# A change to a kernel

A Trainium2 kernel in Tile. Each change is traced through the code before it is run; then its result is given, and at the end why.

## The inputs

From the reference program:

~~~python
D_MODEL = 1024
BATCH = 1
SEQ = 1024
DEPTH = 2
DEC_BATCH = 8
DEC_SEQ = 8
PAST_LEN = 8192
PAGE_SIZE = 128
GM_WIDTH = 1024
GM_GROUPS = 8
GM_GROUP_CH = GM_WIDTH // GM_GROUPS
CHUNK = 128
HEAD_DIM = 64
HEADS_PER_GROUP = 8
DIL_CONFIGS = ((128, 1), (512, 4), (2048, 16))
N_DIL = 3
ATT_QKV_WIDTH = N_DIL * HEADS_PER_GROUP * HEAD_DIM
ATT_OUT_WIDTH = HEADS_PER_GROUP * HEAD_DIM
BAND = 128
ROPE_THETA = 10000.0
RMS_EPS = 1e-6
LN_EPS = 1e-5
NEG = -1e30
kernel_name = 'dilated_gmlp_hybrid_step'
_drawn_inputs = setup_inputs
def setup_inputs(seed: int = 0) -> dict:
    key = jax.random.key(seed)
    ks = jax.random.split(key, 24)
    f32 = jnp.float32
    def nrm(k, shape, scale):
        return scale * jax.random.normal(k, shape, f32)
    in_width = sum(_proj_sizes())
    cshape = lambda win: (DEPTH, DEC_BATCH, min(win, PAST_LEN), 2, HEADS_PER_GROUP, HEAD_DIM)
    return {
        'x_prompt': nrm(ks[0], (BATCH, SEQ, D_MODEL), 1.0),
        'x_sample': nrm(ks[1], (DEC_BATCH, DEC_SEQ, D_MODEL), 1.0),
        'cache_kv_w128': nrm(ks[2], cshape(128), 1.0),
        'cache_kv_w512': nrm(ks[3], cshape(512), 1.0),
        'cache_kv_w2048': nrm(ks[4], cshape(2048), 1.0),
        'c_prompt': nrm(ks[5], (BATCH, D_MODEL), 1.0),
        'c_sample': nrm(ks[6], (DEC_BATCH, D_MODEL), 1.0),
        'w_ada': nrm(ks[7], (DEPTH, D_MODEL, 3 * D_MODEL), 0.5 * D_MODEL ** -0.5),
        'b_ada': nrm(ks[8], (DEPTH, 3 * D_MODEL), 0.01),
        'norm_g': 1.0 + nrm(ks[9], (DEPTH, D_MODEL), 0.05),
        'w_in': nrm(ks[10], (DEPTH, D_MODEL, in_width), D_MODEL ** -0.5),
        'gm_ln_g': 1.0 + nrm(ks[11], (DEPTH, GM_WIDTH), 0.05),
        'gm_ln_b': nrm(ks[12], (DEPTH, GM_WIDTH), 0.02),
        'gm_ws': nrm(ks[13], (DEPTH, GM_GROUPS, CHUNK, CHUNK), CHUNK ** -0.5),
        'gm_bs': 1.0 + nrm(ks[14], (DEPTH, GM_GROUPS, CHUNK), 0.1),
        'w_gm_out': nrm(ks[15], (DEPTH, GM_WIDTH, D_MODEL), GM_WIDTH ** -0.5),
        'w_att_out': nrm(ks[16], (DEPTH, ATT_OUT_WIDTH, D_MODEL), ATT_OUT_WIDTH ** -0.5),
        'w_o': nrm(ks[17], (DEPTH, D_MODEL, D_MODEL), D_MODEL ** -0.5),
        'final_g': 1.0 + nrm(ks[18], (D_MODEL,), 0.05),
    }
def setup_inputs(seed=0):
    import zlib
    import numpy as np
    out = dict(_drawn_inputs(seed))
    spreads = {}
    factors = {'cache_kv_w128': 6.912,
     'cache_kv_w512': 6.9,
     'cache_kv_w2048': 7.074,
     'b_ada': 3.82,
     'gm_ln_b': 2.91,
     'gm_bs': 4.803}
    for name, (base, spread) in spreads.items():
        noise = np.random.default_rng([zlib.crc32(name.encode()), seed]).standard_normal(out[name].shape)
        drawn = base * np.exp(spread * noise) if base else spread * noise
        out[name] = __import__('jax').numpy.asarray(drawn.astype(out[name].dtype))
    for name, factor in factors.items():
        out[name] = (out[name] * factor).astype(out[name].dtype)
    return out
~~~

## The kernel

This version passes the check below. Parts that the changes do not touch are left out, as marked.

~~~python
from collections import deque
from contextlib import ExitStack
import numpy as np
import concourse.bass as bass
import concourse.tile as tile
from concourse import mybir
from concourse._compat import with_exitstack
import concourse._compat as _compat
def _quiet(msg, *args, **kwargs):
    pass
_compat.warn_once_per_call_stack = _quiet
_compat.log.warn_once_per_call_stack = _quiet
try:
    bass.log.warn_once_per_call_stack = _quiet
except Exception:
    pass
FT = mybir.dt.float32
FR = mybir.dt.float32r
AF = mybir.ActivationFunctionType
OP = mybir.AluOpType
AX = mybir.AxisListType
D = 1024
SEQ = 1024
NB = 8
NT = 8
SMP = NB * NT
T = SEQ + SMP
L = 2
PAST = 8192
RMS_EPS = 1e-6
LN_EPS = 1e-5
NEG = -1e30
P0 = (0, 384, 768)
PW = (384, 384, 320)
NP = 3
NSLOT = 21
SLOT = 1152
NH = 8
WARM = 0
XS = 6
RATE = (3.2, 2.8)
SHUF = [(x + 16) % 32 for x in range(32)]
C0 = {"u": 0, "v": 1024, "za": 2048, "q": 3072, "k": 4608, "val": 6144, "zb": 7680, "ga": 8192, "gb": 9216}
CONST = {}
def _col_time():
    c = np.arange(SEQ)
    return 16 * (c % 64) + c // 64
def _group_time(g):
    if g == 2:
        return _col_time()
    x = np.arange(SEQ)
    if g == 1:
        blk, q = x // 128, x % 128
        r4, b, m, i = blk // 2, blk % 2, q // 32, q % 32
        return 16 * (32 * b + i) + r4 + 4 * m
    b, q = x // 128, x % 128
    return 128 * b + 16 * (q % 8) + q // 8
def _head_dim_order():
    p = np.arange(64)
    a, w = p // 32, p % 32
    return (w // 16) * 32 + a * 16 + w % 16
def _chunk_order():
    q = np.arange(128)
    return 16 * (q % 8) + q // 8
def _constants():
    half = 32
    inv = (10000.0 ** (-np.arange(half, dtype=np.float64) / half)).astype(np.float32)
    pos = np.concatenate([_col_time(), np.tile(PAST + np.arange(NT), NB)]).astype(np.float32)
    ang = (inv[:, None] * pos[None, :]).astype(np.float64)
    d = np.tile(_head_dim_order(), 2)
    cos = np.cos(ang)[d % 32].astype(np.float32)
    sin = (np.sin(ang)[d % 32] * np.where(d < 32, -1.0, 1.0)[:, None]).astype(np.float32)
    rope = np.concatenate([cos, sin], axis=1)
    def mask(ok):
        return np.where(ok, 0.0, NEG).astype(np.float32)
    parts = {}
# ... lines 77 to 114 left out
    at, off = {}, 0
    for k, v in parts.items():
        at[k] = (off, v.shape[1])
        off += v.shape[1]
    return rope, np.concatenate(list(parts.values()), axis=1), at
ROPE, PACK, PACK_AT = _constants()
NPACK = PACK.shape[1]
# ... lines 122 to 137 left out
JOBS = _job_list()
def _job_columns(job):
    kind = job[0]
    if kind in ("val", "q", "k"):
        _, g, pr = job
        base = C0[kind] + g * 512 + pr * 128
        if kind == "val":
            return base + np.arange(128)
        d = _head_dim_order()
        return base + np.concatenate([d, 64 + d])
    return C0[kind] + job[1] * 128 + np.arange(128)
class Builder:
    def __init__(self, ctx, tc, a):
# ... lines 151 to 153 left out
        pool = lambda name, bufs, **k: ctx.enter_context(tc.tile_pool(name=name, bufs=bufs, **k))
# ... lines 155 to 159 left out
        self.psum = pool("psum", 1, space=bass.MemoryType.PSUM)
# ... lines 161 to 168 left out
    def nm(self, s):
        self.nname += 1
        return f"{s}{self.nname}"
    def slot(self, shape, dt=FT, name="s"):
        return self.spool.tile(shape, dt, name=self.nm(name), tag="slot")
    def half(self, shape=(128, 384), dt=FT, name="h"):
        return self.hpool.tile(list(shape), dt, name=self.nm(name), tag="half")
    def sm(self, shape, dt=FT, name="m", bufs=2):
        return self.small.tile(list(shape), dt, name=self.nm(name), tag=name, bufs=bufs)
    PB = {"pj": 3, "s": 2, "pt": 1, "o": 1, "mi": 1}
    def ps(self, tag):
        return self.psum.tile([128, 512], FT, name=self.nm("ps" + tag), tag=tag, bufs=self.PB[tag])
    def act(self, dt=FR):
        return self.apool.tile([128, 2, 8, 384], dt, name=self.nm("act"), tag="act")
    def triple(self, n, dt=FT, name="t3"):
        tiles = [self.slot([128, 3, 384], dt, name) for _ in range(-(-n // 3))]
        return [tiles[i // 3][:, i % 3, :] for i in range(n)]
    def pk(self, name):
        o, w = PACK_AT[name]
        return self.pack[:, o:o + w]
    def copy(self, out, in_):
        self.nc.scalar.activation(out, in_, AF.Copy)
    def split(self, hi, lo, src, eng=None):
        self.nc.scalar.activation(hi, src, AF.Copy)
        if eng == "both":
            m = src.shape[-1] // 2
            for e, c in ((self.nc.gpsimd, slice(m)), (self.nc.vector, slice(m, None))):
                e.tensor_tensor(lo[:, c], src[:, c], hi[:, c].bitcast(FT), op=OP.subtract)
        else:
            (eng or self.nc.vector).tensor_tensor(lo, src, hi.bitcast(FT), op=OP.subtract)
    def load(self, out, in_):
        self.nc.sync.dma_start(out, in_)
    def store(self, out, in_, delay=1):
        self.after(lambda: self.nc.sync.dma_start(out, in_), delay)
    def after(self, fn, delay=1):
        self.later.append([delay, fn])
    def run_later(self):
        keep, go = [], []
        for e in self.later:
            e[0] -= 1
            (go if e[0] <= 0 else keep).append(e)
        self.later = keep
        for e in go:
            e[1]()
    def flush_later(self):
        while self.later:
            self.run_later()
    def start_weights(self):
        a, seq = self.a, []
        for l in range(L):
            for j in range(len(JOBS)):
                seq.append(a["win"][l, j])
            for kind in ("B0", "A0", "B1", "O0", "A1", "B2", "O1", "A2", "O2"):
                if kind[0] == "B":
                    seq += [a["watt"][l, i] for i in range(4)]
                else:
                    w = a["wgm"] if kind[0] == "A" else a["wo"]
                    seq += [w[l, c] for c in range(8)]
        self.wseq, self.wraw, self.whl, self.wi = seq, {}, {}, 0
    def w_load(self, n):
        for i in range(self.wi, min(n, len(self.wseq))):
            if i not in self.wraw and i not in self.whl:
                t = self.slot([128, 1024], name="wraw")
                self.load(t, self.wseq[i])
                self.wraw[i] = t
    def w_split(self, i, eng=None):
        if i in self.wraw and i not in self.whl:
            hi = self.slot([128, 1024], FR, "whi")
            lo = self.slot([128, 1024], FR, "wlo")
            self.split(hi, lo, self.wraw.pop(i), eng or self.nc.gpsimd)
            self.whl[i] = (hi, lo)
    def w_get(self, eng=None):
        i = self.wi
        self.w_load(i + 1)
        self.w_split(i, eng)
        r = self.whl.pop(i)
        self.wi += 1
        return r
    def w_ahead(self, eng=None, n=1):
        for i in range(n):
            self.w_split(self.wi + i, eng)
        self.w_load(self.wi + n + 1)
    def half_stream(self, seq, depth=2, ahead=2, engs=(None,)):
        raws = {}
        def raw(i):
            if i < len(seq):
                n = seq[i].shape[-1]
                raws[i] = self.slot([128, n], name="craw")
                self.load(raws[i], seq[i])
        for i in range(ahead):
            raw(i)
        ready = deque()
        n = 0
        for i in range(len(seq)):
            t = raws.pop(i)
            for o in range(0, t.shape[-1], 512):
                hl = self.slot([128, 2, 512], FR, "chl")
                self.split(hl[:, 0], hl[:, 1], t[:, o:o + 512], engs[n % len(engs)])
                n += 1
                if o + 512 == t.shape[-1]:
                    raw(i + ahead)
                ready.append(hl)
                if len(ready) > depth:
                    hl = ready.popleft()
                    yield hl[:, 0], hl[:, 1]
        while ready:
            hl = ready.popleft()
            yield hl[:, 0], hl[:, 1]
    def scores2(self, l):
        nc, a = self.nc, self.a
        sc2 = self.slot([128, 1024], name="sc2")
        self.sc2 = sc2[:, 0:512].rearrange("p (a b) -> p a b", b=128)
        self.swork = sc2[:, 512:1024]
        tiles = {}
        def raw(i):
            if i < 64:
                t = tiles[i] = self.slot([128, 2, 512], name="kq")
                self.load(t[:, 0], a["kc2"][l, i // 8, i % 8])
                q = self.q2_d[l]
                self.load(t[:, 1], bass.AP(tensor=q.tensor, offset=q.offset + i * 512, ap=[[0, 128], [1, 512]]))
        def reduce(i):
            b, r = i // 8, i % 8
            o = self.sc2[:, b // 2, 64 * (b % 2) + 4 * r:64 * (b % 2) + 64]
            pst = list(o.ap[0])[0]
            o = bass.AP(tensor=o.tensor, offset=o.offset, ap=[[pst, 128], [32, 2], [1, 4]])
            nc.vector.tensor_reduce(o, tiles.pop(i)[:, 0].rearrange("p (q h d) -> p q h d", q=2, h=4), axis=AX.X, op=OP.add)
            self.g2_rows = (i + 1) // 8
        raw(0)
# ... lines 297 to 305 left out
    def bg_step(self):
        for q in (self.bgq, self.urgent):
            if q:
                if next(q[0], StopIteration) is StopIteration:
                    q.popleft()
                return True
        return False
    def attending(self):
        return self.att or any(self.pipe)
    def tick(self, n, rate):
        if n == 1:
            self.g2_advance()
        if n >= 1:
            if self.side and next(self.side[0], StopIteration) is StopIteration:
                self.side.popleft()
        if n == 0 and self.attending():
# ... lines 322 to 325 left out
            if self.att:
                self.att_parts(*self.att[0], "q")
        elif n == 1:
            if self.pipe[1]:
                self.att_b(*self.pipe[1])
            if self.att:
                self.att_parts(*self.att[0], "k")
        elif n == 2 and self.pipe[2]:
            self.att_c(*self.pipe[2])
        if self.attending() or self.side:
# ... lines 336 to 341 left out
    def drain(self, more):
        n = 0
        while more():
            self.run_later()
            for i in range(3):
                self.tick(i, 1)
            n += 1
            if n > 3000:
                raise RuntimeError("background work is missing")
        return n
    def hurry(self):
        while self.urgent:
            yield from self.urgent.popleft()
    def idle(self, n):
        yield from self.hurry()
        for _ in range(n):
            yield
    def g2_advance(self):
        if self.g2 is not None and next(self.g2, StopIteration) is StopIteration:
            self.g2 = None
    def busy(self):
        return self.attending() or self.side or self.bgq or self.urgent or self.later or self.g2
    def setup(self):
        nc, a = self.nc, self.a
        self.credit = 0
        ct = self.cpool.tile([128, 8, 9], FT, name="ct")
        self.load(ct, a["cT"])
        self.pack = self.cpool.tile([128, NPACK], FT, name="pack")
        self.mh = self.cpool.tile([128, 4], FT, name="mh")
        nc.vector.memset(self.mh, -0.5)
        self.lnm = self.cpool.tile([128, 4], FT, name="lnm")
        th = self.half(name="cth")[:, :72]
        nc.scalar.activation(th, ct.rearrange("p a b -> p (a b)"), AF.Tanh, scale=0.5)
        sc = self.half(name="csc")[:, :72].rearrange("p (a b) -> p a b", b=9)
        nc.vector.scalar_tensor_tensor(sc, th.rearrange("p (a b) -> p a b", b=9), 1.0, ct, op0=OP.add, op1=OP.mult)
        nc.vector.tensor_scalar(sc, sc, 0.5, None, op0=OP.mult)
        self.chl = self.cpool.tile([128, 8, 18], FR, name="chl")
        self.split(self.chl[:, :, 0:9], self.chl[:, :, 9:18], sc)
        self.ng = self.cpool.tile([128, 3 * L + 1, 8], FT, name="ng")
        self.bada = self.cpool.tile([128, L, 24], FT, name="bada")
        d = lambda shape, name: self.dram.tile(list(shape), FT, name=name, tag=name)
# ... lines 383 to 393 left out
    def late_consts(self):
        a = self.a
        self.load(self.pack, a["pack"])
        self.load(self.ng, a["ngT"])
        self.load(self.bada, a["badaT"])
    def ada(self, l, parts, *how):
        nc = self.nc
        if l not in self.mods:
            m = {}
            m["mod"] = self.cpool.tile([128, 24, 10], FT, name=f"mod{l}", tag=f"mod{l}")
            m["gs"] = self.cpool.tile([128, 8, 9], FT, name=f"gs{l}", tag=f"gs{l}")
            m["gate"] = self.cpool.tile([128, 8, 9], FT, name=f"gate{l}", tag=f"gate{l}")
            self.mods[l] = m
        m = self.mods[l]
        mod = m["mod"]
        st = self.half_stream([self.a["wada"][l, n, kk] for n in parts for kk in range(4)], *how)
        for n in parts:
            ps = self.ps("mi")
            for k in range(8):
                hi, lo = next(st)
                mm = [(18, hi), (9, lo)]
                for w, t in (mm[::-1] if k == 7 else mm):
                    nc.tensor.matmul(ps[0:w, :], self.chl[:, k, 0:w], t, start=(k == 0 and w == 18),
                                     stop=(k == 7 and w == 18))
                yield
            rows = self.slot([128, 512], name="arow")[0:18]
            self.copy(rows, ps[0:18, :])
            yield
            ps = self.ps("mi")
            for j in range(4):
                nc.tensor.matmul(ps[:, j * 10:j * 10 + 10], rows[:, j * 128:j * 128 + 128], self.pk("sela")[0:18, :],
                                 start=True, stop=True)
            nc.vector.tensor_tensor(mod[:, 4 * n:4 * n + 4, :], ps[:, 0:40].rearrange("p (a b) -> p a b", b=10),
                                    self.bada[:, l, 4 * n:4 * n + 4].unsqueeze(2).to_broadcast([128, 4, 10]), op=OP.add)
            if n in (2, 3):
                c = slice(4 * n - 8, 4 * n - 4)
                nc.vector.scalar_tensor_tensor(m["gs"][:, c], mod[:, 4 * n:4 * n + 4, 0:9], 1.0,
                                               self.ng[:, l, c].unsqueeze(2).to_broadcast([128, 4, 9]),
                                               op0=OP.add, op1=OP.mult)
            if n == 5:
                nc.vector.tensor_scalar(m["gate"], mod[:, 16:24, 0:9], 0.25, None, op0=OP.mult)
            yield
    def sumsq(self, x, c, acc, p):
        nc, w = self.nc, PW[p]
        if c == 0:
            nc.scalar.activation(acc[:, :w], x[:, :w], AF.Square)
        else:
            sq = self.half(name="sq")
            nc.scalar.activation(sq[:, :w], x[:, :w], AF.Square)
            nc.vector.tensor_tensor(acc[:, :w], acc[:, :w], sq[:, :w], op=OP.add)
    def rstd(self, acc, p, tag="mi"):
        nc, w = self.nc, PW[p]
        tw = [128, 128, w - 256]
        ps = self.ps(tag)
        for j in range(3):
            nc.tensor.matmul(ps[0:tw[j], 2 * j:2 * j + 2], acc[:, 128 * j:128 * j + tw[j]], self.pk("ones"),
                             start=True, stop=True)
        r = self.sm([128, 4], name="rstd", bufs=3)
        for s, j0, j1 in (((slice(0, 128), 0, 3),) if tw[2] == 128 else ((slice(0, 128), 0, 2), (slice(0, tw[2]), 2, 3))):
            nc.vector.tensor_scalar(r[s, j0:j1], ps[s, 2 * j0:2 * j1:2], 1.0 / D, RMS_EPS, op0=OP.mult, op1=OP.add)
            nc.gpsimd.tensor_tensor(r[s, j0:j1], r[s, j0:j1], self.mh[s, j0:j1], op=OP.pow)
        return r
    def rstd_bc(self, r, p, tag="mi"):
        tw = [128, 128, PW[p] - 256]
        ps = self.ps(tag)
        ident = self.pk("ident")
        for j in range(3):
            s = slice(0, tw[j])
            self.nc.tensor.matmul(ps[:, 128 * j:128 * j + tw[j]], r[s, j:j + 1].to_broadcast([tw[j], 128]), ident[s, s],
                                  start=True, stop=True)
        return ps
    def make_h(self, l, p, x, rbc, h):
# ... lines 466 to 491 left out
    def move_x(self, x, dram, p, out=False):
        for c in range(0, 8, 3):
            n = min(3, 8 - c)
            tile_part = bass.AP(tensor=x[c].tensor, offset=0, ap=[[SLOT, 128], [384, n], [1, PW[p]]])
            dram_part = dram[:, c:c + n, :]
            self.load(*((dram_part, tile_part) if out else (tile_part, dram_part)))
    def warm_up(self, n):
        z = self.slot([128, 512], name="warm")
        self.nc.vector.memset(z, 0.0)
        ps = self.ps("pj")
        for _ in range(n):
            self.nc.tensor.matmul(ps, z[:, 0:128], z, start=True, stop=True)
# ... lines 504 to 508 left out
        def fetch(p):
            self.move_x(xs[p], self.a["xT"][:, :, P0[p]:P0[p] + PW[p]], p)
        def squares(p, c):
            if c == 0:
                accs[p] = self.half(name="acc")
            self.sumsq(xs[p][c], c, accs[p], p)
# ... lines 515 to 528 left out
        for _ in self.ada(0, (0, 2, 1, 3), 3, 4, (self.nc.gpsimd, None) * 10 + (None,) * 12):
# ... lines 530 to 538 left out
        ps = self.ps("pj")
# ... lines 540 to 553 left out
    def w_job(self, eng=None):
        return [t.rearrange("p (k c) -> p k c", c=128) for t in self.w_get(eng)]
# ... lines 556 to 589 left out
        for (o, x), (_, y) in zip(a1, a2):
# ... lines 591 to 596 left out
    def ev_q(self, l, job, p, ps, st):
        self.ev_rope(l, job, p, ps, st)
        if p == 2:
            t = self.cur["q"] = st["t"]
            if job[1] == 2:
                self.after(lambda: self.rows_out(t, self.q2_d[l][:, job[2] * 128:job[2] * 128 + 128]), 2)
    def ev_k(self, l, job, p, ps, st):
        self.ev_rope(l, job, p, ps, st)
        if p == 2:
            self.cur["k"] = st["t"]
            self.cur["st"] = self.sm([128, 32], name="ast", bufs=3)
            u, g = self.cur, job[1]
            self.after(lambda: self.att.extend((u, b) for b in range(8)), 2)
    def ev_val(self, l, job, p, ps, st):
        _, g, pr = job
# ... lines 612 to 623 left out
    def v_transposes(self, u, t, i):
        nc, ident = self.nc, self.pk("ident")
        if i < 2:
            ps = self.ps("mi")
            for j in range(4):
                b = 4 * i + j
                nc.tensor.transpose(ps[:, j * 128:j * 128 + 128], t[:, b * 128:b * 128 + 128], ident)
            self.split(u["v"][i][:, 0, :], u["v"][i][:, 1, :], ps)
        else:
            self.rows_out(t, self.vn_d[u["l"]][u["g"], :, u["pr"] * 128:u["pr"] * 128 + 128])
    def rows_out(self, t, dst):
        ps = self.ps("mi")
        self.nc.tensor.transpose(ps[0:64, 0:128], t[:, SEQ:T], self.pk("ident"))
        v = self.half(name="vnew")[0:64, 0:128]
        self.copy(v, ps[0:64, 0:128])
        self.store(dst, v)
    def nprev(self, g, b):
        return 0 if g == 2 else (b > 0 if g == 0 else b % 2)
# ... lines 642 to 665 left out
        q, k, st = u["q"], u["k"], u["st"]
# ... lines 667 to 676 left out
        mask = self.pk(f"mask{g}")
# ... lines 678 to 693 left out
        ps = self.ps("pt")
# ... lines 695 to 708 left out
        ps = self.ps("o")
# ... lines 710 to 742 left out
        ps = self.ps("mi")
        nc.tensor.transpose(ps[0:32, 0:128], u["st"], self.pk("ident"))
# ... lines 745 to 761 left out
    def combine(self, l, pr, n0):
# ... lines 763 to 766 left out
        self.load(r, bass.AP(tensor=d.tensor, offset=d.offset, ap=[[128, 16], [4096, 3], [2048, 2], [1, 128]]))
# ... lines 768 to 782 left out
        f = self.f_d[l][pr]
        self.store(bass.AP(tensor=f.tensor, offset=f.offset, ap=[[128, 16], [2048, 3], [1, 128]]), e)
        yield
        yield
        y = self.slot([128, SEQ], name="y")
        for c0 in (0, 384, 768):
            w = min(384, SEQ - c0)
            ft = self.slot([128, 3, 384], name="f")
            for g in range(3):
                self.load(ft[:, g, :w], bass.AP(tensor=f.tensor, offset=f.offset + g * 2048 + c0,
                                                ap=[[1024, 2], [0, 64], [1, w]]))
            yield
            for i, g in enumerate((2, 1, 0)):
# ... lines 796 to 798 left out
                else:
                    nc.vector.tensor_tensor(ft[:, g, :w], o, ft[:, g, :w], op=OP.mult)
                    nc.vector.tensor_tensor(y[:, c0:c0 + w], y[:, c0:c0 + w], ft[:, g, :w], op=OP.add)
            yield
        self.y[l, pr] = y
    def tanh_half(self, ps, w):
        th = self.half(name="th")[:, :w]
        self.nc.scalar.activation(th, ps, AF.Tanh, scale=0.5)
        return th
    def silu2(self, ps, w, name="z2"):
        th = self.tanh_half(ps, w)
        z = self.half(name=name)[:, :w]
        self.nc.vector.scalar_tensor_tensor(z, th, 1.0, ps, op0=OP.add, op1=OP.mult)
        return z
    def ev_zb(self, l, job, p, ps, st):
# ... lines 814 to 817 left out
        z = self.silu2(ps, w)
        wp = min(w, SEQ - P0[p])
        s = slice(P0[p], P0[p] + wp)
        self.nc.vector.tensor_tensor(y[:, s], y[:, s], z[:, :wp], op=OP.mult)
        if p == 2:
            self.nc.vector.tensor_copy(self.zbs[:, c, :], z[:, wp:w])
            self.store(self.yb_d[l][c][:, :SEQ], y)
            del self.y[l, c]
            if c == 3:
                del self.cos, self.sin, self.oacc, self.cur
    def ev_g(self, l, c, p, ps, i):
        th = self.tanh_half(ps, PW[p])
        self.store(self.gs_d[l][p][:, c, i, :], th)
    def ev_ga(self, l, job, p, ps, st):
        self.ev_g(l, job[1], p, ps, 0)
    def ev_gb(self, l, job, p, ps, st):
        self.ev_g(l, job[1], p, ps, 1)
    def ev_v(self, l, job, p, ps, st):
        c = job[1]
        if p == 0:
            self.sp[c] = self.slot([128, T], name="sp")
        for o, x in self.group_views(self.sp[c], ps, 0, p):
            self.nc.scalar.activation(o, x, AF.Gelu_apprx_tanh)
        if c == 7 and p == 2:
            self.urgent.append(self.gmlp(l))
    def gmlp(self, l):
        nc, a, ident = self.nc, self.a, self.pk("ident")
        lng, lnb = self.ng[:, L + 1 + l], self.ng[:, 2 * L + 1 + l]
        ones = self.pk("ones")
        sp = self.sp
        off = a["bsP"].offset + l * 1536
        for n in (8, 0, 1, 2, 3, 4, 5, 6, 7):
            if n == 8:
                wsb = self.slot([128, 2, 8, 64], name="wsb")
                wm, bs = wsb[0:64, 0], wsb[:, 1]
                self.load(wm, a["wmS"][l])
                self.load(bs, bass.AP(tensor=a["bsP"].tensor, offset=off + 1024, ap=[[0, 128], [1, 512]]))
            elif n == 0:
                wm = self.slot([128, 8, 128], name="wm")
                self.load(wm, a["wmT"][l])
                bs = self.slot([128, 8, 128], name="bs")
                self.load(bs, bass.AP(tensor=a["bsP"].tensor, offset=off, ap=[[0, 128], [1, 1024]]))
            if n in (8, 0):
                for _ in range(4):
                    yield
                w = 64 if n else 128
                r = slice(0, w)
                mask = self.pk("wsmask")[r] if n else self.pk("wmask")
                nc.vector.tensor_tensor(wm, wm, mask.unsqueeze(1).to_broadcast([w, 8, w]), op=OP.mult)
                yield
                yield
                per = 512 // w
                for i in range(8 // per):
                    ps = self.ps("s")
                    nc.tensor.matmul(ps, ones[r, 0:1].to_broadcast([w, 128]),
                                     wm[:, per * i:per * i + per].rearrange("p a b -> p (a b)"), start=True, stop=True)
                    for c in range(per):
                        o = bs[:, per * i + c]
                        nc.vector.scalar_tensor_tensor(o, ps[:, w * c:w * c + w], lnb[:, per * i + c:per * i + c + 1], o,
                                                       op0=OP.mult, op1=OP.add)
                yield
            rows, tok = (128, slice(128 * n, 128 * n + 128)) if n < 8 else (64, slice(SEQ, T))
            r = slice(0, rows)
            s = [self.ps("s") for _ in range(2)]
            for c in range(8):
                nc.tensor.transpose(s[c // 4][r, 128 * (c % 4):128 * (c % 4) + 128], sp[c][:, tok], ident)
            bn = self.sm([128, 2, 6], name="bn")
            mv = self.sm([128, 4], name="mv")
            for i in range(2):
                nc.vector.bn_stats(bn[r, i], s[i][r])
            nc.vector.bn_aggr(mv[r, 0:2], bn[r].rearrange("p a b -> p (a b)"))
            nc.vector.tensor_scalar(mv[r, 2:3], mv[r, 1:2], LN_EPS, None, op0=OP.add)
            nc.gpsimd.tensor_tensor(mv[r, 3:4], mv[r, 2:3], self.mh[r, 0:1], op=OP.pow)
            yield
            vn = self.slot([128, D], name="vn")
            for i in range(2):
                nc.vector.tensor_scalar(vn[r, 512 * i:512 * i + 512], s[i][r], mv[r, 0:1], mv[r, 3:4],
                                        op0=OP.subtract, op1=OP.mult)
            if n == 8:
                for i in range(2):
                    cs = slice(512 * i, 512 * i + 512)
                    g = self.slot([128, 2, 512], name="lng")
                    for e, x in enumerate((a["lng"], a["lnb"])):
                        self.load(g[r, e], bass.AP(tensor=x.tensor, offset=x.offset + l * D + 512 * i, ap=[[0, rows], [1, 512]]))
                    nc.vector.tensor_tensor(g[r, 0], g[r, 0], vn[r, cs], op=OP.mult)
                    nc.vector.tensor_tensor(g[r, 0], g[r, 0], g[r, 1], op=OP.add)
                    self.store(a["ogm"][l][:, cs], g[r, 0])
            yield
            yield
            o = [self.ps("pt"), self.ps("o")]
            for c in range(8):
                nc.tensor.matmul(o[c // 4][:, 128 * (c % 4):128 * (c % 4) + rows], vn[r, 128 * c:128 * c + 128],
                                 wm[:, c, :], start=True, stop=True)
            for c in range(8):
                nc.vector.scalar_tensor_tensor(sp[c][:, tok], o[c // 4][:, 128 * (c % 4):128 * (c % 4) + rows],
                                               lng[:, c:c + 1], bs[:, c],
                                               op0=OP.mult, op1=OP.add)
            yield
        self.gm_done = True
    def ev_za(self, l, job, p, ps, st):
        self.zz[p] = self.silu2(ps, PW[p], "zz")
    def ev_u(self, l, job, p, ps, st):
        nc, c, w = self.nc, job[1], PW[p]
        self.drain(lambda: not self.gm_done)
        gu = self.half(name="gu")[:, :w]
        nc.scalar.activation(gu, ps, AF.Gelu_apprx_tanh)
        nc.vector.tensor_tensor(gu, gu, self.zz.pop(p), op=OP.mult)
        for o, x in self.group_views(self.sp[c], gu, 0, p):
            nc.vector.tensor_tensor(x, x, o, op=OP.mult)
        self.store(self.ya_d[l][p][:, c, :], gu)
    def sample(self, l):
        nc, a, ident = self.nc, self.a, self.pk("ident")
        whole = self.apool.tile([128, 6144], FR, name=self.nm("qb"), tag="act")
        big = whole[:, 0:1792]
# ... lines 932 to 934 left out
        work = self.swork
        ysb = self.sm([64, 8, SMP], name="ysb", bufs=1)
        for t, d in ((qs, self.qs_d[l]), (kn, self.kn_d[l])):
            self.load(t, d.rearrange("c p t -> p c t"))
        nc.gpsimd.memset(whole[:, 0:1792].bitcast(FT), 0.0)
        nc.vector.memset(whole[:, 1792:3584].bitcast(FT), 0.0)
        pstep = list(big.ap[0])[0]
        def diag(off, ap, h2):
            v = big[64 * h2:64 * h2 + 64]
            return bass.AP(tensor=v.tensor, offset=v.offset + off, ap=[[pstep, 64]] + ap)
        seq = []
        for rg in range(4):
            for x in ("k", "v"):
                for b in (2 * rg, 2 * rg + 1):
                    if x == "v":
                        seq += [a["vc2"][l, b, i] for i in range(4)]
                    seq += [a[x + "c1"][l, b, i] for i in range(2)] + [a[x + "c0"][l, b]]
        st = self.half_stream(seq)
        rows = work[:, 0:408]
        yield from self.idle(10)
        for rg in range(4):
            for b2 in range(2):
                b = 2 * rg + b2
                cols = slice(8 * b, 8 * b + 8)
                for h2 in range(2):
                    for o, ap, src in self.q_places(qs, slice(64 * h2, 64 * h2 + 64), cols, h2):
                        hi, lo = diag(o, ap, h2), diag(o + 32, ap, h2)
                        self.copy(hi, src)
                        nc.vector.tensor_tensor(lo, src, hi.bitcast(FT), op=OP.subtract)
                knh = self.sm([128, 2, 12, 8], FR, name="knh", bufs=1)
                self.split(knh[:, 0], knh[:, 1], kn[:, :, cols])
                yield from self.idle(3)
                s = [self.ps("s") for _ in range(2)]
                for i in range(5):
                    hi, lo = next(st)
                    g = 1 if i < 4 else 0
                    base = 256 * i
                    for kt in range(4):
                        first = i in (0, 4) and kt % 2 == 0
                        last = kt % 2 == 1 and i in (3, 4)
                        c = slice(kt * 128, kt * 128 + 128)
                        mm = [(64, hi), (32, lo)]
                        for m, t in (mm[::-1] if last else mm):
                            nc.tensor.matmul(s[kt // 2][0:m, (g - 1) % 2 * 128:(g - 1) % 2 * 128 + 128],
# ... lines 979 to 989 left out
                for qd in range(2):
                    t = self.sm([32, 280], name="slo", bufs=1)
                    self.copy(t, s[qd][32:64, 0:280])
                    nc.vector.tensor_tensor(rows[64 * b2 + 32 * qd:64 * b2 + 32 * qd + 32, 0:280], s[qd][0:32, 0:280], t,
                                            op=OP.add)
                yield
                yield from self.hurry()
            while self.g2 is not None and self.g2_rows < 2 * rg + 2:
                self.g2_advance()
            pp = self.ps("mi")
            nc.tensor.transpose(pp[:, 0:128], self.sc2[:, rg], ident)
            self.copy(rows[:, 280:408], pp[:, 0:128])
            mx = self.sm([128, 4], name="smx")
            nc.vector.tensor_tensor_reduce(out=rows, in0=rows, in1=self.pk("smask"), scale=1.0, scalar=-3e38,
                                           op0=OP.add, op1=OP.max, accum_out=mx[:, 0:1])
            nc.vector.tensor_scalar(mx[:, 1:2], mx[:, 0:1], -0.125, None, op0=OP.mult)
            nc.scalar.activation(rows, rows, AF.Exp, bias=mx[:, 1:2], scale=0.125, accum_out=mx[:, 2:3])
            nc.vector.reciprocal(mx[:, 3:4], mx[:, 2:3])
            nc.vector.tensor_scalar(rows, rows, mx[:, 3:4], None, op0=OP.mult)
            yield from self.idle(4)
            pp = self.ps("mi")
            for g, o in ((0, 128), (1, 0), (2, 280)):
                nc.tensor.transpose(pp[:, 128 * g:128 * g + 128], rows[:, o:o + 128], ident)
            nc.tensor.transpose(pp[0:24, 384:512], rows[:, 256:280], ident)
            pn = self.half([128, 384], name="pn")
            nn = self.half([128, 384], name="pnn")
# ... lines 1016 to 1018 left out
            for b2 in range(2):
# ... lines 1020 to 1022 left out
                for g in range(3):
                    self.load(vraw[8 * g:8 * g + 8], self.vn_d[l][g, 8 * b:8 * b + 8, :])
                self.split(vw[:, 0], vw[:, 1], vraw)
                for o, src in self.p_places(pt2, pt1, pn, nn, b2):
                    hi, lo = o[0], o[1]
                    self.copy(hi, src)
                    nc.vector.tensor_tensor(lo, src, hi.bitcast(FT), op=OP.subtract)
                yield from self.idle(3)
                ob = self.ps("pt")
                for m, e in ((128, 0), (64, 1)):
# ... lines 1033 to 1063 left out
    def q_places(self, qs, pr, cols, h2):
        out = []
        for g in range(3):
            src = qs[pr, 4 * g:4 * g + 4, cols].rearrange("p (a b) t -> p a b t", b=2)
            out.append((1024 + 256 * g + h2, [[128, 2], [66, 2], [4, 8]], src))
            if g == 1:
                for f in range(2):
                    out.append((16 * f + h2, [[128, 2], [66, 2], [260, 4]], src[:, :, :, 4 * f:4 * f + 4]))
        return out
    def p_places(self, pt2, pt1, pn, nn, b2):
        out = []
        def at(t, off, ap, rows=128):
            pst = list(t.ap[0])[0]
            return [bass.AP(tensor=t.tensor, offset=t.offset + off + e, ap=[[pst, rows]] + ap) for e in (0, 64)]
        src = lambda g: pn[:, 128 * g + 64 * b2:128 * g + 64 * b2 + 64].rearrange("p (q t h) -> p q t h", q=2, h=4)
        out.append((at(pt2, 0, [[32, 2], [132, 8], [1, 4]]), src(2)))
        for f in range(2):
            out.append((at(pt1, 16 * f, [[32, 2], [132, 4], [1, 4]]), src(1)[:, :, 4 * f:4 * f + 4, :]))
        out.append((at(pt1, 512, [[1, 64]]), pn[:, 64 * b2:64 * b2 + 64]))
        out.append((at(pt1, 640, [[1, 64]], 24), nn[0:24, 64 * b2:64 * b2 + 64]))
        return out
    def prep(self, src, nk, p, hi, lo):
        for k0 in range(0, nk, 3):
            n = min(3, nk - k0)
            t = self.slot([128, 3, 384], name="prep")
            self.load(t[:, :n, :PW[p]], src(k0, n))
            yield
            for k in range(k0, k0 + n):
                self.split(hi[k][:, :PW[p]], lo[k][:, :PW[p]], t[:, k - k0, :PW[p]])
                yield
    def products(self, ps, w, ws, hs, nk):
        n = 0
        for k in range(nk):
            for a, b in ((0, 0), (0, 1), (1, 0)):
                self.nc.tensor.matmul(ps[:, :w], ws[a][:, k, :], hs[b][k][:, :w], start=(n == 0), stop=(n == 3 * nk - 1))
                n += 1
    def prep_b(self, l, p, yb):
        t = self.triple(8, FR, "ybh")
        yb[p] = (t[:4], t[4:])
        s = slice(P0[p], P0[p] + PW[p])
        yield from self.prep(lambda k0, n: self.yb_d[l][k0:k0 + n, :, s].rearrange("c p t -> p c t"), 4, p, *yb[p])
# ... lines 1105 to 1110 left out
        def step(n=1):
            self.run_later()
            for _ in range(n):
                if work and next(work[0], StopIteration) is StopIteration:
                    work.popleft()
        pend = {}
        def start(name, gen):
            def run():
                yield from gen
                del pend[name]
                yield
            pend[name] = True
            work.append(run())
        def need(name):
            while name in pend:
                step()
        def prep_a(p):
            t = self.act()
            ya[p] = [[t[:, e, k, :] for k in range(8)] for e in range(2)]
            yield from self.prep(lambda k0, n: self.ya_d[l][p][:, k0:k0 + n, :], 8, p, *ya[p])
        def gate_load(p, c, i, gt):
            if c < 8:
                n = min(3, 8 - c)
                t = self.slot([128, 3, 384], name="gt")
                self.load(t[:, :n, :PW[p]], self.gs_d[l][p][:, c:c + n, i, :])
                for j in range(n):
                    gt[c + j] = t[:, j, :PW[p]]
# ... lines 1138 to 1259 left out
    def run(self):
# ... lines 1261 to 1265 left out
        for l in range(L):
# ... lines 1267 to 1273 left out
            self.oacc = self.apool.tile([128, 6, SEQ], FT, name=self.nm("oacc"), tag="act")
# ... lines 1275 to 1310 left out
INS = ("xT", "cT", "pack", "rope", "ngT", "badaT", "wada", "win", "watt", "wgm", "wo", "lng", "lnb", "wmT", "wmS", "bsP",
       "kc2", "kc1", "kc0", "vc2", "vc1", "vc0")
OUTS = {"oy": (128, 8, T), "ok": (L, 3, 4, 128, T), "ov": (L, 3, 4, 128, T), "ogm": (L, SMP, D)}
@with_exitstack
def kernel_body(ctx: ExitStack, tc: tile.TileContext, aps):
    Builder(ctx, tc, aps).run()
def _layout(x_prompt, x_sample, cache_kv_w128, cache_kv_w512, cache_kv_w2048, c_prompt, c_sample, w_ada, b_ada, norm_g,
# ... lines 1318 to 1347 left out
    bs = f(gm_bs)
    o["bsP"] = cc(np.concatenate([bs[:, :, co].reshape(L, -1), np.tile(bs[:, :, :8], (1, 1, 8)).reshape(L, -1)], axis=1))
# ... lines 1350 to 1364 left out
def kernel(**inputs):
# ... lines 1366 to 1372 left out
    for name in INS:
        x = laid[name]
        arrays[f"in_{name}_dram"] = x
        aps[name] = nc.dram_tensor(f"in_{name}_dram", x.shape, _mybir.dt.from_np(x.dtype), kind="ExternalInput").ap()
    for name, shape in OUTS.items():
        aps[name] = nc.dram_tensor(f"out_{name}_dram", shape, FT, kind="ExternalOutput").ap()
# ... lines 1379 to 1399 left out
~~~

## The check

Each version is built for the chip and then run in the instruction-level simulator with its race detector on. The run must end, and the outputs must be finite and agree with the reference within bounds. A version can fail by a data race, a semaphore race, a deadlock, NaN or inf, wrong values, a read of memory that it has not written, or a refusal by the build. The simulator fills memory that was never written with NaN and refuses most reads of bytes that still belong to an earlier tile. Tile gives a tile its slot at its first write; tiles of one tag take their slots in the order in which the code first writes them, while other ready work may be reordered; a deadlock over slots is found when the kernel is built.

## Change 1, to the kernel above

~~~diff
--- before.py
+++ after.py
@@ -257,6 +257,7 @@
                 self.load(raws[i], seq[i])
         for i in range(ahead):
             raw(i)
+        yield
         ready = deque()
         n = 0
         for i in range(len(seq)):
@@ -268,6 +269,8 @@
                 if o + 512 == t.shape[-1]:
                     raw(i + ahead)
                 ready.append(hl)
+                if n == depth:
+                    yield
                 if len(ready) > depth:
                     hl = ready.popleft()
                     yield hl[:, 0], hl[:, 1]
@@ -407,6 +410,10 @@
         m = self.mods[l]
         mod = m["mod"]
         st = self.half_stream([self.a["wada"][l, n, kk] for n in parts for kk in range(4)], *how)
+        for _ in range(2):
+            next(st)
+            for _ in range(0 if how else 3):
+                yield
         for n in parts:
             ps = self.ps("mi")
             for k in range(8):
@@ -846,38 +853,42 @@
         ones = self.pk("ones")
         sp = self.sp
         off = a["bsP"].offset + l * 1536
-        for n in (8, 0, 1, 2, 3, 4, 5, 6, 7):
+        con = {}
+        def tokens(n):
+            return (slice(0, 128), slice(128 * n, 128 * n + 128)) if n < 8 else (slice(0, 64), slice(SEQ, T))
+        def constants(n):
             if n == 8:
                 wsb = self.slot([128, 2, 8, 64], name="wsb")
                 wm, bs = wsb[0:64, 0], wsb[:, 1]
                 self.load(wm, a["wmS"][l])
                 self.load(bs, bass.AP(tensor=a["bsP"].tensor, offset=off + 1024, ap=[[0, 128], [1, 512]]))
-            elif n == 0:
+            else:
                 wm = self.slot([128, 8, 128], name="wm")
                 self.load(wm, a["wmT"][l])
                 bs = self.slot([128, 8, 128], name="bs")
                 self.load(bs, bass.AP(tensor=a["bsP"].tensor, offset=off, ap=[[0, 128], [1, 1024]]))
-            if n in (8, 0):
-                for _ in range(4):
-                    yield
-                w = 64 if n else 128
-                r = slice(0, w)
-                mask = self.pk("wsmask")[r] if n else self.pk("wmask")
-                nc.vector.tensor_tensor(wm, wm, mask.unsqueeze(1).to_broadcast([w, 8, w]), op=OP.mult)
+            con[n] = wm, bs
+            yield from steps(4)
+            w = 64 if n else 128
+            r = slice(0, w)
+            mask = self.pk("wsmask")[r] if n else self.pk("wmask")
+            nc.vector.tensor_tensor(wm, wm, mask.unsqueeze(1).to_broadcast([w, 8, w]), op=OP.mult)
+            yield from steps(2)
+            per = 512 // w
+            for i in range(8 // per):
+                ps = self.ps("s")
+                nc.tensor.matmul(ps, ones[r, 0:1].to_broadcast([w, 128]),
+                                 wm[:, per * i:per * i + per].rearrange("p a b -> p (a b)"), start=True, stop=True)
+                for c in range(per):
+                    o = bs[:, per * i + c]
+                    nc.vector.scalar_tensor_tensor(o, ps[:, w * c:w * c + w], lnb[:, per * i + c:per * i + c + 1], o,
+                                                   op0=OP.mult, op1=OP.add)
+            yield
+        def steps(n):
+            for _ in range(n):
                 yield
-                yield
-                per = 512 // w
-                for i in range(8 // per):
-                    ps = self.ps("s")
-                    nc.tensor.matmul(ps, ones[r, 0:1].to_broadcast([w, 128]),
-                                     wm[:, per * i:per * i + per].rearrange("p a b -> p (a b)"), start=True, stop=True)
-                    for c in range(per):
-                        o = bs[:, per * i + c]
-                        nc.vector.scalar_tensor_tensor(o, ps[:, w * c:w * c + w], lnb[:, per * i + c:per * i + c + 1], o,
-                                                       op0=OP.mult, op1=OP.add)
-                yield
-            rows, tok = (128, slice(128 * n, 128 * n + 128)) if n < 8 else (64, slice(SEQ, T))
-            r = slice(0, rows)
+        def stats(n):
+            r, tok = tokens(n)
             s = [self.ps("s") for _ in range(2)]
             for c in range(8):
                 nc.tensor.transpose(s[c // 4][r, 128 * (c % 4):128 * (c % 4) + 128], sp[c][:, tok], ident)
@@ -888,7 +899,9 @@
             nc.vector.bn_aggr(mv[r, 0:2], bn[r].rearrange("p a b -> p (a b)"))
             nc.vector.tensor_scalar(mv[r, 2:3], mv[r, 1:2], LN_EPS, None, op0=OP.add)
             nc.gpsimd.tensor_tensor(mv[r, 3:4], mv[r, 2:3], self.mh[r, 0:1], op=OP.pow)
-            yield
+            return s, mv
+        def normalise(n, s, mv):
+            r, _ = tokens(n)
             vn = self.slot([128, D], name="vn")
             for i in range(2):
                 nc.vector.tensor_scalar(vn[r, 512 * i:512 * i + 512], s[i][r], mv[r, 0:1], mv[r, 3:4],
@@ -898,21 +911,41 @@
                     cs = slice(512 * i, 512 * i + 512)
                     g = self.slot([128, 2, 512], name="lng")
                     for e, x in enumerate((a["lng"], a["lnb"])):
-                        self.load(g[r, e], bass.AP(tensor=x.tensor, offset=x.offset + l * D + 512 * i, ap=[[0, rows], [1, 512]]))
+                        self.load(g[r, e], bass.AP(tensor=x.tensor, offset=x.offset + l * D + 512 * i, ap=[[0, 64], [1, 512]]))
                     nc.vector.tensor_tensor(g[r, 0], g[r, 0], vn[r, cs], op=OP.mult)
                     nc.vector.tensor_tensor(g[r, 0], g[r, 0], g[r, 1], op=OP.add)
                     self.store(a["ogm"][l][:, cs], g[r, 0])
-            yield
-            yield
+            return vn
+        def spatial(n, vn):
+            r, tok = tokens(n)
+            wm, bs = con[8 if n == 8 else 0]
+            rows = r.stop
             o = [self.ps("pt"), self.ps("o")]
             for c in range(8):
                 nc.tensor.matmul(o[c // 4][:, 128 * (c % 4):128 * (c % 4) + rows], vn[r, 128 * c:128 * c + 128],
                                  wm[:, c, :], start=True, stop=True)
             for c in range(8):
                 nc.vector.scalar_tensor_tensor(sp[c][:, tok], o[c // 4][:, 128 * (c % 4):128 * (c % 4) + rows],
-                                               lng[:, c:c + 1], bs[:, c],
-                                               op0=OP.mult, op1=OP.add)
+                                               lng[:, c:c + 1], bs[:, c], op0=OP.mult, op1=OP.add)
+        before = None
+        yield from constants(8)
+        for n in (8, 0, 1, 2, 3, 4, 5, 6, 7):
+            sm = stats(n)
             yield
+            if before:
+                spatial(*before)
+            yield
+            before = n, normalise(n, *sm)
+            if n == 8:
+                yield from steps(2)
+                spatial(*before)
+                before = None
+                yield from constants(0)
+            else:
+                yield from steps(1)
+        yield
+        spatial(*before)
+        yield
         self.gm_done = True
     def ev_za(self, l, job, p, ps, st):
         self.zz[p] = self.silu2(ps, PW[p], "zz")
@@ -951,7 +984,11 @@
                     seq += [a[x + "c1"][l, b, i] for i in range(2)] + [a[x + "c0"][l, b]]
         st = self.half_stream(seq)
         rows = work[:, 0:408]
-        yield from self.idle(10)
+        yield from self.idle(4)
+        next(st)
+        yield from self.idle(4)
+        next(st)
+        yield from self.idle(2)
         for rg in range(4):
             for b2 in range(2):
                 b = 2 * rg + b2
@@ -963,7 +1000,7 @@
                         nc.vector.tensor_tensor(lo, src, hi.bitcast(FT), op=OP.subtract)
                 knh = self.sm([128, 2, 12, 8], FR, name="knh", bufs=1)
                 self.split(knh[:, 0], knh[:, 1], kn[:, :, cols])
-                yield from self.idle(3)
+                yield from self.idle(3 if b else 3)
                 s = [self.ps("s") for _ in range(2)]
                 for i in range(5):
                     hi, lo = next(st)
~~~

### Trace

1. Hunks in order.
 - `half_stream`: a bare `yield` after the first `raw(i)` calls, and another when `n == depth`. Touches tag "slot" (`craw`, `chl`).
 - `ada`: two `next(st)`, each followed by three yields unless `how` is given.
 - `gmlp`: constants move into `constants(n)`, results into `con`; stats, normalise and spatial are split and staggered. Touches tags "s", "pt", "o", "slot", and small tags `bn` and `mv`.
 - `gmlp` n == 8: `[0, rows]` becomes `[0, 64]`.
 - `sample`: `idle(10)` becomes 4, `next`, 4, `next`, 2.
 - `sample`: `idle(3 if b else 3)`, the same value.

2. Do the priming yields leak a None into `hi, lo = next(st)`? With depth 2 and 1024-wide tiles, call 1 loads raws 0 and 1 and yields. Call 2 splits (i=0, o=0), n=1, then (i=0, o=512), n=2, calls `raw(2)`, appends, and yields at `n == depth`. The test `len(ready) > depth` is 2 > 2, false. Call 3 splits n=3, the length is 3, and the first pair is yielded. `n` passes each value once, so exactly two None values appear. Both consumers discard exactly two.

3. Depth 3, ahead 4 is the start-up call `self.ada(0, (0, 2, 1, 3), 3, 4, ...)`. Call 1 loads four raws. Call 2 runs n=1, 2 (i=0) and n=3 (i=1, o=0), then yields with three ready. Call 3 gives n=4 and pops pair 0. `how` is a nonempty tuple, so no outer yields are added and `first_h` sees the same step count. Per part, `ada` takes 8 pairs from 4 tiles of two halves: 16 tiles give 32 pairs for four parts. The tail `while ready` is unchanged, so the pairs arrive whole and in order.

4. Does another caller of `half_stream` exist? The printed callers are `ada` and `sample`. Parts of `stage_b`, `stage_o`, `scores2` and `run` are left out; no printed line shows a third.

5. Default-`how` `ada` gains six yields. Could its result be read too early? The mods are created on the first `next`, before the priming. The reader's wait is in left-out lines of `run`. The printed `drain(more)` loops until its condition clears, and `busy` includes `self.side`. Whether layer 1 waits that way is not shown.

6. `gmlp` names. `constants` uses `steps`, defined before the first call. `con[n] = wm, bs` is set before its first yield. For n=8, `wm` is [64, 8, 64] and `w` is 64; for n=0, `w` is 128. `spatial(8)` reads `con[8]`; `spatial(0..7)` reads `con[0]`. `r.stop` is 64 or 128. `[0, 64]` equals the old `rows`, since that branch runs only at n=8. Operands and engines are those of the old code.

7. Run the loop. n=8: `constants(8)` finishes, then `stats(8)`, yield, `before` is None, yield, `normalise(8)`, two yields, `spatial(8)`, `constants(0)`. n=0: `stats(0)`, two yields, `normalise(0)`, one yield. n=1: `stats(1)`, yield, `spatial(0)`, yield, `normalise(1)`. n=7: `stats(7)`, `spatial(6)`, `normalise(7)`, yield. After the loop come a yield, `spatial(7)`, a yield and `gm_done = True`. All nine token blocks are done once.

8. Does `stats(n+1)` before `spatial(n)` see changed data? `stats(1)` reads columns 128 to 255 of `sp[c]`; `spatial(0)` writes columns 0 to 127. `stats(7)` reads 896 to 1023 and `spatial(6)` writes 768 to 895. These are disjoint, and each block is transposed before it is overwritten.

9. PSUM. "s" has two slots: `stats(1)` takes both, and the prior pair was last read by `normalise(0)`, traced earlier. `spatial(0)` uses "pt" and "o", which are different banks. `constants(0)` takes "s" after `normalise(8)`; its four-column group uses two "s" tiles, each read by the following `scalar_tensor_tensor`. Every matmul has `start=True, stop=True`, into disjoint columns that no later matmul accumulates onto. The Trainium skill's PSUM page says a first_mm matmul clears bits over the bank but not data, so neighbouring column groups keep their values.

10. Slots and small tiles. `spatial(n)` is issued before `vn` of n+1 is first written, so only one `vn` needs to be live, as before. `mv` and `bn` have two slots and one live generation: `mv` of n is last read in `normalise(n)`, before `stats(n+1)`. `wsb` ends at `spatial(8)`, before `wm` and `bs` for n=0 are loaded. The `gmlp` peak does not grow.

11. New suspicion: two yields now lie between `stats` and `normalise`. Can another user take "s" there, wait for it, and have its "slot" tile ordered ahead of `vn`? That would be a cycle. The printed "s" users are `gmlp` and `sample`, with attention plausible in left-out lines. `bg_step` serves `bgq` first, then `urgent`. Once `sample` pops `gmlp` through `hurry`, it is suspended inside `yield from self.urgent.popleft()` and cannot allocate "s". Its `hurry` points come in `idle` and after the rows were read, so no `sample` pair is live. If `bg_step` has started `gmlp` itself from `urgent` and `sample` is then added to `bgq`, its next `idle` runs `gmlp` onward first, before its own `s`. For attention, the old code already had one yield in that gap. Also `ev_zb` deletes `self.oacc`, which suggests attention is over by then, but the job order is left out.

12. `sample` priming. After `idle(4)` two raws are held; after the next, two `chl` and two raws, four slots. An `idle` may now run a whole `gmlp` while four slots are held at the start. Does that exceed old conditions? In the old loop, `hurry` at `yield from self.idle(3)` for b=1 also ran with `st` holding two `chl` plus two raws. So that state already exists mid-run, though not at this position. The other tiles live at the start (weights, `sp`, `y`, `kq`) depend on hidden lines, so a total out of 21 cannot be formed. The steps sum to 10, as before.

13. Does the early stream read anything unwritten? Its sources are external inputs `vc2`, `kc1` and so on. `qs` and `kn` are still loaded before the first idle. In `ada`, `self.chl` is first used after priming, unchanged.

14. Weighing. Indices, counts and values all close. Remaining risks are slot or bank cycles from changed interleaving: longer "s" holding, `sample` holding four slots earlier, and six more steps in `ada`. The riskiest new access is `stats(n+1)` reading `sp` ahead of `spatial(n)`, closed by `tok` being `slice(128 * n, 128 * n + 128)`. The forecast is a pass, with a deadlock over slots as the main alternative.

Verdict before the run: it passes the check (chance of passing: 77 in 100).

### Result

The version passed the check.

## Why change 1 passed

A near version deadlocked:

~~~text
DeadlockException: Deadlock detected!
Tile bs1870_11762 (needed by I-11763, InstDMACopy from kernel.py::200) is waiting for a slot of tag 'slot' of pool 'slots' (bufs=21); all of that tag's slots are held by chl1844_11544, chl1846_11565, craw1843_11534, craw1847_11568, lng1867_11750, lng1868_11755, sc21205_7085, sp1675_10222, sp1697_10369, sp1721_10589, sp1744_10806, sp1764_10956, sp1786_11105, sp1802_11235, sp1824_11381, vn1866_11747, whi1855_11683, wlo1856_11684, wm1869_11760, wraw1857_11687, wsb1851_11626.
[cut]
~~~

From that version to this one:

~~~diff
--- before.py
+++ after.py
@@ -938,6 +938,10 @@
             before = n, normalise(n, *sm)
             if n == 8:
+                yield from steps(2)
+                spatial(*before)
+                before = None
                 yield from constants(0)
-            yield from steps(1)
+            else:
+                yield from steps(1)
         yield
         spatial(*before)
@@ -981,9 +985,9 @@
         st = self.half_stream(seq)
         rows = work[:, 0:408]
-        yield from self.idle(5)
+        yield from self.idle(4)
         next(st)
-        yield from self.idle(5)
+        yield from self.idle(4)
         next(st)
-        yield from self.idle(3)
+        yield from self.idle(2)
         for rg in range(4):
             for b2 in range(2):
@@ -997,5 +1001,5 @@
                 knh = self.sm([128, 2, 12, 8], FR, name="knh", bufs=1)
                 self.split(knh[:, 0], knh[:, 1], kn[:, :, cols])
-                yield from self.idle(3 if b else 6)
+                yield from self.idle(3 if b else 3)
                 s = [self.ps("s") for _ in range(2)]
                 for i in range(5):
~~~

The place most easily broken is the handover from n = 8 to the full-size constants. There the code runs `yield from steps(2)`, `spatial(*before)`, `before = None`, and only then `yield from constants(0)`, which first writes `wm` and `bs`.

The near version called `constants(0)` straight after `normalise(8)`. Its message has `bs1870` waiting on a `slot` tag with all 21 slots held. Eight are `sp`. Four more are `vn1866`, `wsb1851`, `lng1867` and `lng1868`.

`spatial(8)`, the last reader of `vn` and `wsb`, stood after `stats(0)`, so after the waiting load. The two `lng` tiles wait for `self.store(a["ogm"]...)`, which `after` defers to a later `run_later`. With no yield between, those stores likely followed the `bs` load too; the consecutive numbers 1866 to 1870 fit this.

In the passing version the two yields give `run_later` a chance to issue the stores (the lines that call it between background steps are left out), and `spatial(8)`, now coded before the new loads, lets the other two tiles go first. The deciding rule, which fits the message: a release coded after a blocked first write can close a cycle when it cannot run ahead of that write.

The idle counts in `sample` differ as well. Their separate share is not run.

On a chip. No chip run of this version is shown, and a pass in the simulator leaves that open.

The trace in hindsight. The forecast was right. Step 10 decided it: `wsb` ends at `spatial(8)` before `wm` and `bs` for n=0 are loaded. It left out the two `lng` tiles, whose deferred stores need the yields that `steps(2)` supplies, and step 14 named the `sp` read as riskiest instead of this handover. Step 7 had listed those two yields without using them. Steps 4, 5, 11 and 12 leaned on left-out lines. The pass settles their doubts about slot and bank cycles for this build, including four stream slots held early in `sample`.

To carry over. When a generator is re-staggered in a Tile kernel, check at each new first write that enough older tiles of that tag have their last readers, deferred stores included, already issued in code order to leave it a slot.
